# A change to a kernel

A Trainium2 kernel in raw Bass. Each change is traced through the code before it is run; then its result is given, and at the end why.

## The inputs

From the reference program:

~~~python
D_MODEL = 1024
BATCH = 1
SEQ = 512
DEPTH = 2
GRID_W = 64
CTX_LEN = 256
EPS = 1e-6
F32 = jnp.float32
A_HEADS = 4
A_HEAD_DIM = 64
A_WIDTH = A_HEADS * A_HEAD_DIM
A_CHUNK = 128
B_HEADS = 8
B_NOPE = 64
B_ROPE = 32
B_QK = B_NOPE + B_ROPE
B_V = 64
B_WIDTH = B_HEADS * B_V
B_Q_RANK = 256
B_KV_RANK = 128
B_QBLOCK = 128
ROPE_THETA = 10000.0
C_HEADS = 4
C_DK = 64
C_DV = 64
C_KWIDTH = C_HEADS * C_DK
C_WIDTH = C_HEADS * C_DV
C_CHUNK = 64
D_MIX = A_WIDTH + B_WIDTH + C_WIDTH
IN_SPLITS = (A_WIDTH, A_WIDTH, B_Q_RANK, B_KV_RANK, B_ROPE, C_KWIDTH, C_KWIDTH, C_KWIDTH, C_WIDTH, C_WIDTH)
D_IN = sum(IN_SPLITS)
SPLIT_IDX = tuple(sum(IN_SPLITS[:i + 1]) for i in range(len(IN_SPLITS) - 1))
P_HEADS = 8
P_KEY_DIM = 256
P_N_KEYS = 128
P_N_EXPERTS = P_N_KEYS * P_N_KEYS
P_TOPK = 16
P_TOKEN_BLOCK = 128
kernel_name = 'hybrid_dit_gmlp_mla_hgrn2_peer'
_drawn_inputs = setup_inputs
def setup_inputs(seed: int = 0) -> dict:
    key = jax.random.key(seed)
    ks = jax.random.split(key, 26)
    def nrm(k, shape, scale=1.0):
        return jax.random.normal(k, shape, dtype=F32) * scale
    def gain(k, shape):
        return 1.0 + 0.02 * jax.random.normal(k, shape, dtype=F32)
    return {
        'x': nrm(ks[0], (BATCH, SEQ, D_MODEL)),
        'c': nrm(ks[1], (BATCH, D_MODEL)),
        'ctx': nrm(ks[2], (BATCH, CTX_LEN, D_MODEL)),
        'c_ctx': nrm(ks[3], (D_MODEL,)),
        'ln1_w': gain(ks[4], (DEPTH, D_MODEL)),
        'ln2_w': gain(ks[5], (DEPTH, D_MODEL)),
        'w_mod': nrm(ks[6], (DEPTH, D_MODEL, 6 * D_MODEL), 0.5 * D_MODEL ** -0.5),
        'b_mod': nrm(ks[7], (DEPTH, 6 * D_MODEL), 0.02),
        'w_in': nrm(ks[8], (DEPTH, D_MODEL, D_IN), D_MODEL ** -0.5),
        'w_out': nrm(ks[9], (DEPTH, D_MIX, D_MODEL), D_MIX ** -0.5),
        'a_norm_w': gain(ks[10], (DEPTH, A_WIDTH)),
        'a_w_s': nrm(ks[11], (DEPTH, A_HEADS, A_CHUNK, A_CHUNK), A_CHUNK ** -0.5),
        'a_b_s': gain(ks[12], (DEPTH, A_HEADS, A_CHUNK)),
        'b_q_norm_w': gain(ks[13], (DEPTH, B_Q_RANK)),
        'b_w_uq': nrm(ks[14], (DEPTH, B_Q_RANK, B_HEADS * B_QK), B_Q_RANK ** -0.5),
        'b_kv_norm_w': gain(ks[15], (DEPTH, B_KV_RANK)),
        'b_w_ukv': nrm(ks[16], (DEPTH, B_KV_RANK, B_HEADS * (B_NOPE + B_V)), B_KV_RANK ** -0.5),
        'b_q_head_norm_w': gain(ks[17], (DEPTH, B_QK)),
        'b_k_head_norm_w': gain(ks[18], (DEPTH, B_QK)),
        'c_lb_logits': nrm(ks[19], (DEPTH, 2, C_KWIDTH)),
        'c_out_norm_w': gain(ks[20], (DEPTH, C_DV)),
        'p_w_q': nrm(ks[21], (DEPTH, D_MODEL, P_HEADS * P_KEY_DIM), D_MODEL ** -0.5),
        'p_sub_keys': nrm(ks[22], (DEPTH, P_HEADS, 2, P_N_KEYS, P_KEY_DIM // 2), (P_KEY_DIM // 2) ** -0.5),
        'p_u': nrm(ks[23], (DEPTH, P_N_EXPERTS, D_MODEL), D_MODEL ** -0.5),
        'p_v': nrm(ks[24], (DEPTH, P_N_EXPERTS, D_MODEL), 1.0),
    }
def setup_inputs(seed=0):
    import zlib
    import numpy as np
    out = dict(_drawn_inputs(seed))
    spreads = {}
    factors = {'a_norm_w': 2.968,
     'a_b_s': 3.076,
     'b_q_norm_w': 7.634,
     'b_kv_norm_w': 4.848,
     'b_q_head_norm_w': 7.867,
     'b_k_head_norm_w': 6.51,
     'c_out_norm_w': 3.658}
    for name, (base, spread) in spreads.items():
        noise = np.random.default_rng([zlib.crc32(name.encode()), seed]).standard_normal(out[name].shape)
        drawn = base * np.exp(spread * noise) if base else spread * noise
        out[name] = __import__('jax').numpy.asarray(drawn.astype(out[name].dtype))
    for name, factor in factors.items():
        out[name] = (out[name] * factor).astype(out[name].dtype)
    return out
~~~

## The kernel

This version passes the check below. Parts that the changes do not touch are left out, as marked.

~~~python
from collections import defaultdict
from contextlib import ExitStack
import numpy as np
import concourse.bass as bass
from concourse import mybir
P = 128
DEPTH = 2
D = 1024
KD = D // P
NCTX, NLAT = 256, 512
T = NCTX + NLAT
NTT = T // P
# ... lines 13 to 20 left out
LAT, CTX = (NCTX, NLAT, 0), (0, NCTX, 1)
# ... lines 22 to 31 left out
MOD_LATER = DEPTH * MOD_TILES - MOD_FIRST
# ... lines 33 to 35 left out
assert NEXT0[-1] + MOD_NEXT[-1] == DEPTH * MOD_TILES
# ... lines 37 to 39 left out
IN_TILES, OUT_TILES, WQ_TILES, EXPERT_TILES = 18, 8, 16, 256
LAYER_TILES = IN_TILES + OUT_TILES + WQ_TILES + EXPERT_TILES
PLAIN_TILES = IN_TILES + OUT_TILES + WQ_TILES
N_TILES = DEPTH * LAYER_TILES
# ... lines 44 to 57 left out
HALF = P // 2
DENSE = ((NCTX + HALF, NLAT - HALF), (NCTX + P + HALF, NLAT - P - HALF))
GATHERED = (((0, P), (P, P), (NCTX, HALF)), ((NCTX, P), (NCTX + P, HALF)))
PICKS = PH * TOPK
UNITS = tuple(sum(PICKS * n // P for _, n in g) for g in GATHERED)
UNIT0 = (0, UNITS[0])
PAIRS = ((0, 2, 16, 0), (2, 2, 8, 32), (4, 4, 4, 48), (8, 8, 2, 64))
NCAND = 80
RESIDENT = (tuple((k, 0, DENSE[0][1], k, 0) for k in range(KD - 1)),
# ... lines 67 to 72 stand in the diff
def route_order(layer):
    whole = [s // P for s, n in GATHERED[layer] if n == P]
    return whole + list(range(DENSE[layer][0] // P, NTT))
def segs_of(layer, context_too):
    return (LAT, CTX) if context_too or layer < DEPTH - 1 else (LAT,)
class Counts:
# ... lines 79 to 81 left out
    def at(self, sem, count):
        return count if self.i is None else self.i * self.rate[sem] + count
    def upto(self, sem, k=1):
        self.n[sem] += k
        return self.at(sem, self.n[sem])
    def bank(self, sem):
        return self.n[sem] % 4
    def enter(self, i, rate):
        self.i, self.rate, self.entry = i, rate, dict(self.n)
    def leave(self, count):
        for sem in list(self.n):
            gained = self.n[sem] - self.entry.get(sem, 0)
            assert not gained or gained == self.rate.get(sem), (sem, gained, self.rate.get(sem))
            self.n[sem] = self.entry.get(sem, 0) + count * gained
        self.i = None
def build_program(nc, mod_pairs, mod_tiles, tiles, x_in, consts, params, bmod, cond, cond_rows, arow, aws, bw, keys, lblog, rope, expert_pairs, rows0, rows1, gates, out):
# ... lines 98 to 108 left out
    residents_added = semaphore("residents_added")
# ... lines 110 to 117 left out
    y_full = semaphore("y_full")
# ... lines 119 to 122 left out
    tile_passed = semaphore("tile_passed")
# ... lines 124 to 126 left out
    psum_A_free = semaphore("psum_A_free")
    x_landed = semaphore("x_landed")
# ... lines 129 to 131 left out
    dve_chain = semaphore("dve_chain")
# ... lines 133 to 137 left out
    sq_ready = semaphore("sq_ready")
# ... lines 139 to 190 left out
    x_ready = semaphore("x_ready")
    x_added = semaphore("x_added")
# ... lines 193 to 206 left out
    out_stored = semaphore("out_stored")
# ... lines 208 to 214 left out
    xT = place("xT", [P, KD, T])
# ... lines 216 to 224 left out
    mod = place("mod", [P, DEPTH * MOD_TILES, 2])
    modA = place("modA", [P, DEPTH, 2, KD, 2])
    par = place("par", [P, DEPTH, NPAR])
    bm = place("bm", [P, DEPTH * MOD_TILES])
# ... lines 229 to 232 left out
    ident2 = place("ident2", [P, HALF])
    RB = at[0]
    assert RB + 75520 <= nc.sbuf_usable_end, (RB + 75520, nc.sbuf_usable_end)
    def in_r(name, offset, shape, dt=F32):
        assert offset + int(np.prod(shape[1:])) * 4 <= nc.sbuf_usable_end - RB, name
# ... lines 238 to 242 left out
    ident, ones, bones, iota = const(P), const(P), const(P), const(P)
# ... lines 244 to 246 left out
    assert o[0] == CW
# ... lines 248 to 329 left out
    def h_token(j):
        return h_wide[:, :, NCTX:NCTX + HALF] if j == 2 else h_wide[:, 0:KD, j * P:(j + 1) * P]
    def as_h(ap, j):
        return ap.rearrange("p (k t) -> p k t", t=HALF if j == 2 else P)
    def y_token(j):
        return y_last[:] if j == 2 else y_tok[:, :, j * P:(j + 1) * P]
    W_hi, W_lo, gel, g_in, rows = [], [], [], [], []
    for l in range(DEPTH):
# ... lines 338 to 340 left out
                                      (rows, "rows", [P, RINGS[l], 2 * D], F32)):
            bufs.append(in_r("%s%d" % (name, l), at_r, shape, dt))
            at_r += int(np.prod(shape[1:])) * 4
        assert at_r <= 67328
    psV = nc.alloc_psum_tensor("psV", [P, 4, 512], F32)
    psA = nc.alloc_psum_tensor("psA", [P, 4, 512], F32)
    def resident(q):
        return psV[:, q] if q < 4 else psA[:, q - 3]
    def y_bank(j, c):
        return psV[:, 0] if j == 2 else psA[:, 2 * j + c]
    IN0 = [l * LAYER_TILES for l in range(DEPTH)]
    OUT0 = [n + IN_TILES for n in IN0]
    WQ0 = [n + OUT_TILES for n in OUT0]
    EX0 = [n + WQ_TILES for n in WQ0]
    uq = w_uq[:, 0:2048].rearrange("p (k n) -> p k n", k=2)
    ukv = w_uq[:, 2048:3072]
    chunk_f = list(range(NTT))
    chunk_b = [1, 0] + list(range(NTT - 1, 1, -1))
    def recurrence_units(l):
# ... lines 360 to 364 left out
    def tile_row(n):
        l, t = divmod(n, LAYER_TILES)
        assert t < PLAIN_TILES
        return l * PLAIN_TILES + t
    block = sem_ctx.enter_context(nc.Block())
    held = [[] for _ in range(DEPTH)]
    out_full = [[] for _ in range(DEPTH)]
    out_bank = [[] for _ in range(DEPTH)]
    score_full = [[] for _ in range(DEPTH)]
    @block.tensor
    def _(pe):
        seen = Counts()
# ... lines 377 to 379 left out
        def mm(out_, lhsT, rhs, start, stop, last=False):
            ins = nc.tensor.matmul(out_, lhsT, rhs, start=start, stop=stop)
            if passed[0] and not last:
                ins.then_inc(tile_passed, passed[0])
                passed[0] = 0
            return ins
# ... lines 386 to 391 left out
        def three(out_, a_hi, a_lo, b_hi, b_lo, start, stop):
            mm(out_, a_hi, b_hi, start, False)
            mm(out_, a_hi, b_lo, False, False)
            return mm(out_, a_lo, b_hi, False, stop, last=stop)
        def feature_tile(ring, segs, banks=2):
            w = next_tile()
            ps, full, free = (psA, psum_A_full, psum_A_free) if ring == "A" else (psV, psum_V_full, psum_V_free)
            f = seen.bank(free)
            pe.wait_ge(free, seen.upto(free, banks))
            order, ready = fresh[0] or (range(KD), None)
            fresh[0] = None
            for b, (s, n, _) in enumerate(segs):
                for i, c in enumerate(order):
# ... lines 405 to 408 left out
            ins.then_inc(full, banks)
# ... lines 410 to 423 left out
        def sum_rows(segs, matrix, src, steps=1, rows=P):
            f = seen.bank(psum_A_free)
            pe.wait_ge(psum_A_free, seen.upto(psum_A_free, 2))
            for b, (s, n, _) in enumerate(segs):
                for k in range(steps):
                    ins = mm(psA[0:rows, f + b, 0:n], matrix, src(k)[:, s:s + n], k == 0, k == steps - 1,
                             last=k == steps - 1)
            ins.then_inc(psum_A_full, 2)
        def modulation():
            f = seen.bank(psum_V_free)
            pe.wait_ge(psum_V_free, seen.upto(psum_V_free, 4))
            for m in range(PE_SLOTS):
                pe.wait_ge(mod_landed[m], seen.upto(mod_landed[m], 16))
                for j in range(2):
                    for c in range(KD):
                        ins = nc.tensor.matmul(psV[:, f, 4 * m + 2 * j:4 * m + 2 * j + 2], mod_w[m][:, j, c], c_raw[:, c],
                                               start=c == 0, stop=c == KD - 1)
            ins.then_inc(psum_V_full, 4)
        def sum_squares(f, k, segs):
            pe.wait_ge(sq_ready, seen.upto(sq_ready))
            for b, (s, n, _) in enumerate(segs):
                ins = mm(psA[:, f + b, 0:n], ones, sq[:, k % 2, s:s + n], k == 0, k == KD - 1, last=b == len(segs) - 1)
# ... lines 446 to 477 left out
        def gated_mlp(l):
# ... lines 479 to 481 left out
            for hp in range(2):
                f = seen.bank(psum_V_free)
                pe.wait_ge(psum_V_free, seen.upto(psum_V_free, 2))
                for b, (s, n, _) in enumerate(segs):
                    for t in range(n // P):
                        tt = s // P + t
                        for hd in range(2):
                            h = 2 * hp + hd
                            ins = mm(psV[64 * hd:64 * hd + 64, f + b, t * P:(t + 1) * P], av[:, tt, 64 * h:64 * h + 64],
                                     a_wsT[:, h], True, True, last=hd == 1)
                ins.then_inc(psum_V_full, 2)
        def hgrn(l):
# ... lines 494 to 497 left out
            for tt in range(NTT):
                f = seen.bank(psum_A_free)
                pe.wait_ge(psum_A_free, seen.upto(psum_A_free, 2))
                for dt in range(4):
                    ins = nc.tensor.transpose(psA[:, f, dt * P:(dt + 1) * P], lf[:, dt, tt * P:(tt + 1) * P], ident)
# ... lines 503 to 505 left out
            for i in range(NTT - 1):
                f = seen.bank(psum_V_free)
                pe.wait_ge(psum_V_free, seen.upto(psum_V_free, 2))
                for d in range(2):
                    c = (chunk_f, chunk_b)[d][i]
                    for t in range(2):
                        dt = 2 * d + t
                        ins = mm(psV[:, f, dt * P:(dt + 1) * P], khT[:, c, dt], ci[:, c, t * P:(t + 1) * P],
                                 True, True, last=dt == 3)
# ... lines 515 to 517 left out
            def scores(u):
# ... lines 519 to 524 left out
                corners = [(hd, half) for half in range(2) for hd in range(2)]
                rows = [slice(64 * hd, 64 * hd + 64) for hd in range(2)]
                for li in range(1, NLB):
                    for hd, half in corners:
                        mm(psV[rows[half], f + hd, (li - 1) * 64:li * 64], lvl[rows[hd], 0, li, rows[half]],
                           lvl[rows[hd], 1, li, rows[half]], True, True)
                for hd, half in corners:
                    cs = slice(tt * P + 64 * half, tt * P + 64 * half + 64)
                    mm(psV[rows[half], f + hd, 384:448], kk_sum[rows[hd], hp, cs], cq[rows[hd], hp, cs], True, True)
                for hd, half in corners:
                    ins = mm(psV[rows[half], f + hd, 448:512], lvl[rows[hd], 0, 0, rows[half]],
                             lvl[rows[hd], 1, 0, rows[1 - half]], True, True, last=hd == 1 and half == 1)
                ins.then_inc(psum_V_full, 2)
            def output(u, fo):
# ... lines 539 to 541 left out
                o_ = psA[:, fo, t * P:(t + 1) * P]
                ins = mm(o_, states[:, hp, tt], lf[:, hp, own_tokens], True, False, last=True)
                if u + 1 < len(units):
                    ins.then_inc(unit_passed, 1)
                mm(o_, states[:, 2 + hp, tt], lf[:, 2 + hp, own_tokens], False, False)
                pe.wait_ge(psum_V_free, score_full[l][u] + 4)
                corners = [(hd, half) for half in range(2) for hd in range(2)]
                for li in range(NLB):
                    for hd, half in corners:
                        h = 2 * hp + hd
                        hs = slice(64 * half, 64 * half + 64)
                        c0 = t * P + 64 * half
                        mm(psA[64 * hd:64 * hd + 64, fo + half, c0:c0 + 64], ci[hs, tt, h * 64:(h + 1) * 64],
                           attm[hs, u % 2, hd, li], half == 1 and li == 0, half == 1 and li == NLB - 1, last=True)
                for hd, half in corners:
                    h = 2 * hp + hd
                    hs = slice(64 * half, 64 * half + 64)
                    c0 = t * P + 64 * (1 - half)
# ... lines 560 to 580 left out
        def attention(l):
# ... lines 582 to 622 left out
            def turned_scores(h, s, n, j):
                f = seen.bank(psum_A_free)
                pe.wait_ge(psum_A_free, seen.upto(psum_A_free, 2))
                for b in range(2):
                    c = (2 * j + b) * P
                    ins = mm(psA[:, f + b, 0:n], kn[0:BQK + 1, h % 2, c:c + P], qn[0:BQK + 1, h % 2, s:s + n], True, True,
                             last=True)
# ... lines 630 to 646 left out
            for tt in range(NTT):
                f = seen.bank(psum_A_free)
                pe.wait_ge(psum_A_free, seen.upto(psum_A_free, 1))
                mm(psA[:, f, :], bkv[:, tt * P:(tt + 1) * P], ukv[:, 512:1024], True, True, last=True)\
# ... lines 651 to 653 left out
            for h in range(-1, BH):
# ... lines 655 to 673 left out
                if now and context:
                    turned_scores(h, 0, NCTX, 0)
# ... lines 676 to 693 left out
                last = (0, NCTX, 0) if context else (s1, n1, 2)
                if now:
                    values(h, *last, (0,))
                if after:
                    max_rows(h + 1)
                if now:
                    values(h, *last, (1,))
# ... lines 701 to 711 left out
        def route(l):
            segs = segs_of(l, False)
            pe.wait_ge(keys_landed, seen.upto(keys_landed, 16))
            def score(t):
# ... lines 716 to 718 left out
                for b, (s, n, _) in enumerate(segs):
                    for j in range(n // P):
                        ins = mm(psV[:, f + b, j * P:(j + 1) * P], q_hp[:, t % 2, s + j * P:s + (j + 1) * P],
                                 keysT[:, t], True, True, last=(j + 1) * P == n)
# ... lines 723 to 728 left out
            for t0, count in GATHERED[l]:
                f = seen.bank(psum_A_free)
                pe.wait_ge(psum_A_free, seen.upto(psum_A_free, 2))
                for p0 in range(0, P, count):
                    for k in range(KD):
                        o_ = psA[p0:p0 + count, f + k // 4, (k % 4) * P:(k % 4 + 1) * P]
                        mm(o_, h_hi[:, k, t0:t0 + count].bitcast(F32), ident, True, False)
                        ins = mm(o_, h_lo[:, k, t0:t0 + count].bitcast(F32), ident, False, True, last=True)
# ... lines 737 to 739 left out
            for n in range(OUT0[l], EX0[l]):
                seen.n[raw_landed[n % RAW]] += 16
            mod_bank, mod_done = f, [0]
            def modulate(count):
                for i in range(mod_done[0], mod_done[0] + count):
                    mod_tile(psV[:, mod_bank, 2 * i:2 * i + 2], (EX0[l] + i) % RAW)
                mod_done[0] += count
            s0, n0 = DENSE[l]
            for i, tt in enumerate(range(s0 // P, (s0 + n0) // P)):
# ... lines 749 to 752 left out
                for j in range(3):
                    ins = nc.tensor.transpose(psA[:, f, j * P:(j + 1) * P], sel[:, j], ident)
# ... lines 755 to 758 left out
            for n in range(EX0[l], EX0[l] + EXPERT_TILES, 2):
                seen.n[raw_landed[n % RAW]] += 16
        def build_gates(l):
            tb0, tb1 = gate_blocks(l)
            assert not passed[0]
            with pe.Fori(0, (tb1 - tb0) // 2) as i:
                seen.enter(i, {oh_ready: 2 * GROUPS, oh_first: 2 * GROUPS, oh_last: GROUPS, psum_A_free: 2 * GROUPS})
                for g in range(2 * GROUPS):
# ... lines 767 to 772 left out
                    for j in range(4):
                        ins = mm(psA[:, f, j * P:(j + 1) * P], onehot[:, g % 4, 1, j], onehot[:, g % 4, 0, j], True, True,
                                 last=True)
# ... lines 776 to 779 left out
        def experts(l):
# ... lines 781 to 790 left out
            pieces = RESIDENT[l]
            def apply_v(w, c, part, first=False, end=False):
                for i in part:
                    k, a, b, q, c0 = pieces[i]
                    closing = all(p[3] != q for p in pieces[i + 1:])
                    ins = three(resident(q)[:, c0:c0 + b - a], split_hi[:, w, k], split_lo[:, w, k], W_hi[l][:, c, a:b],
                                W_lo[l][:, c, a:b], first and c0 == 0, end and closing)
                    if end and i == len(pieces) - 1:
                        ins.then_inc(resident_full, 1)
            def cycled(w0, w1):
                k = CYCLED[l]
                pe.wait_ge(gelu_ready, seen.at(gelu_ready, seen.n[gelu_ready] + 2))
                for c, w in enumerate((w0, w1)):
# ... lines 804 to 835 left out
            superblock(first=True)
            rate = {hi_done: 4, lo_done: 4, gelu_ready: 2, w_ready: 2, cycled_free: 1}
            with pe.Fori(0, NSUPER - 2) as i:
                seen.enter(i, rate)
                superblock()
            seen.leave(NSUPER - 2)
# ... lines 842 to 859 stand in the diff
        pe.sem_inc(oh_passed, 3)
        pe.sem_inc(acc_free, 1)
        pe.sem_inc(psum_V_free, 4)
        pe.sem_inc(psum_A_free, 4)
        pe.sem_inc(gelu_ready, 2)
        modulation()
        for l in range(DEPTH):
# ... lines 867 to 876 left out
    def _(sp):
        seen = Counts()
# ... lines 879 to 901 left out
        def load_pairs(l, first, end):
            rounds = (end - first) // 2
            with sp.Fori(0, rounds) as i:
                seen.enter(i, {hi_done: 4, lo_done: 4})
                for b in range(2):
                    load_pair(EX0[l] + 2 * (first + b), i * 2 + (l * EXPERT_TILES // 2 + first + b))
            seen.leave(rounds)
            for p in range(first + 2 * rounds, end):
                load_pair(EX0[l] + 2 * p, l * EXPERT_TILES // 2 + p)
        def later_modulation(l, first, count, n0):
            slots = [(n0 + n) % RAW for n in range(RAW)]
            for n, b in enumerate(slots):
# ... lines 914 to 916 left out
            with sp.Fori(0, count // RAW - 1) as i:
                seen.enter(i, {mod_passed: RAW})
                for n, b in enumerate(slots):
                    sp.wait_ge(mod_passed, seen.upto(mod_passed))
                    sp.dma_start(raw[:, b, :], mod_tiles[i * RAW + (first + RAW + n)]).then_inc(raw_landed[b], 16)
            seen.leave(count // RAW - 1)
            for n, b in enumerate(slots):
# ... lines 924 to 926 left out
                elif n % 2:
                    sp.dma_start(raw[:, b - 1:b + 1, :], expert_pairs[l * EXPERT_TILES // 2 + n // 2]).then_inc(raw_landed[b - 1], 16)
# ... lines 929 to 931 left out
        for l in range(DEPTH):
            load_many(done, OUT0[l])
            later_modulation(l, OWN0[l] - MOD_FIRST, MOD_OWN[l], OUT0[l])
            load_many(OUT0[l] + RAW, EX0[l])
            later_modulation(l, NEXT0[l] - MOD_FIRST, MOD_NEXT[l], EX0[l])
            load_pair(EX0[l] + 4, l * EXPERT_TILES // 2 + 2)
# ... lines 938 to 945 left out
            load_pairs(l, 3, EXPERT_TILES // 2)
            done = EX0[l] + EXPERT_TILES
    @block.gpsimd
    def _(pool):
        seen = Counts()
# ... lines 951 to 953 left out
        for k in range(KD):
            pool.dma_start(xT[:, k, :], x_in[:, k, :]).then_inc(x_landed, 16)
# ... lines 956 to 962 left out
        for l in range(DEPTH):
# ... lines 964 to 967 left out
            for u, (hp, _, tt, _) in enumerate(recurrence_units(l)):
# ... lines 969 to 974 left out
                for li, m in enumerate(LEVELS):
# ... lines 976 to 990 left out
            def first_one_hots(i, last):
                for g in range(2 * GROUPS):
                    pool.wait_ge(oh_passed, seen.at(oh_passed, base + g - 2 + (2 * GROUPS * steps if last else 0)))
                    pool.wait_ge(pool_chain, seen.upto(pool_chain))
                    if not last:
# ... lines 996 to 1013 left out
            def gather(u):
# ... lines 1015 to 1017 left out
                if u == last * PICKS:
# ... lines 1019 to 1024 left out
            pool.wait_ge(picked, seen.upto(picked, len(GATHERED[l])))
            last = len(GATHERED[l]) - 1
            cols = slice(last * PICKS, last * PICKS + HALF)
            pool.dma_start(pick_i[HALF:P, cols], spare_i[0:HALF]).then_inc(pick_moved, 16)
            pool.dma_start(pick_g[HALF:P, cols], spare_g[0:HALF]).then_inc(pick_moved, 16)
            share = UNITS[l] // NSUPER
            for s in range(NSUPER):
                for u in range(s * share, (s + 1) * share):
                    gather(u)
# ... lines 1034 to 1044 stand in the diff
        seen.n[psum_A_free] = 4
        A = nc.scalar.activation
        splits = [0]
        def split_to(end):
            while splits[0] < end:
                n = splits[0]
                splits[0] += 1
                if n % LAYER_TILES < PLAIN_TILES or n % 2 == 0:
                    act.wait_ge(raw_landed[n % RAW], seen.upto(raw_landed[n % RAW], 16))
                if n >= SPLIT:
                    act.wait_ge(tile_passed, seen.at(tile_passed, n - SPLIT + 1))
                A(split_hi[:, n % SPLIT].rearrange("p k n -> p (k n)"), raw[:, n % RAW, :], ACT.Copy).then_inc(hi_done, 1)
                act.wait_ge(hi_done, seen.upto(hi_done))
        def pair(f):
            return psA[:, f:f + 2, :].rearrange("p b n -> p (b n)")
        def square(k, t0):
            if k >= 2:
                act.wait_ge(sq_used, seen.upto(sq_used))
            A(sq[:, k % 2, t0:T], xT[:, k, t0:T], ACT.Square).then_inc(sq_ready, 1)
            act.wait_ge(sq_ready, seen.upto(sq_ready))
        def norm(l, which):
            segs = segs_of(l, which == 0)
# ... lines 1067 to 1072 stand in the diff
            for b, (s, n, _) in enumerate(segs):
                ins = A(root[:, s:s + n], psA[:, f + b, 0:n], ACT.Ln, bias=EPS_COL, scale=1.0 / D)
            ins.then_inc(psum_A_free, 2)
            act.wait_ge(psum_A_free, seen.upto(psum_A_free, 2))
            A(root[:, t0:T], root[:, t0:T], ACT.Exp, scale=-0.5).then_inc(root_ready, 1)
            act.wait_ge(root_ready, seen.upto(root_ready))
            for k in range(KD):
                act.wait_ge(tmp_ready, seen.upto(tmp_ready))
                for s, n, j in segs:
                    shift = mod[:, l * 48 + which * 24 + k, j:j + 1]
# ... lines 1083 to 1085 left out
                if l == 0 and which == 0 and k == 3:
                    split_to(1)
        def copy_pair(f, segs, fn, dst, rows=slice(0, P), src_rows=None, **kw):
            src_rows = src_rows or rows
            for b, (s, n, _) in enumerate(segs):
# ... lines 1091 to 1098 left out
        def in_projection(l):
            own = segs_of(l, False)
            both = segs_of(l, True)
            for p in range(IN_TILES):
                split_to(min(IN0[l] + p + 4, OUT0[l]))
# ... lines 1104 to 1148 left out
            banks = []
            for t in range(2):
                banks.append(seen.bank(psum_A_full))
                act.wait_ge(psum_A_full, seen.upto(psum_A_full, 2))
            for t in range(2):
                copy_pair(banks[t], own, ACT.Copy, au[:, t]).then_inc(psum_A_free, 2)
                act.wait_ge(psum_A_free, seen.upto(psum_A_free, 2))
            for t in range(2):
                f, full = held[l][2 * t:2 * t + 2]
                act.wait_ge(psum_V_full, full)
                for b, (s, n, _) in enumerate(own):
                    ins = A(cg[:, t, s:s + n], psV[:, f + b, 0:n], ACT.Silu)
# ... lines 1161 to 1163 left out
        def latent_root(j, segs, width):
# ... lines 1165 to 1167 left out
            for b, (s, n, _) in enumerate(segs):
# ... lines 1169 to 1183 left out
        def hgrn(l):
# ... lines 1185 to 1190 left out
            for d, part in enumerate((cb_f, cb_b)):
# ... lines 1192 to 1203 left out
            for u, (hp, s, tt, end) in enumerate(units):
# ... lines 1205 to 1209 left out
        def attention(l):
# ... lines 1211 to 1215 left out
            def project_q(h):
# ... lines 1217 to 1220 left out
                for b, (s, n, _) in enumerate(own):
# ... lines 1222 to 1226 left out
            def project_k(h):
                f = seen.bank(psum_A_full)
                act.wait_ge(psum_A_full, seen.upto(psum_A_full, 2))
                for b, (s, n, _) in enumerate(both):
# ... lines 1231 to 1235 left out
            def roots(hp=None):
                f = seen.bank(psum_A_full)
                act.wait_ge(psum_A_full, seen.upto(psum_A_full, 2))
                for b, (s, n, _) in enumerate(own):
# ... lines 1240 to 1244 left out
                for b, (s, n, _) in enumerate(both):
# ... lines 1246 to 1248 left out
                if hp is not None:
# ... lines 1250 to 1253 left out
                    for b, (s, n, _) in enumerate(own):
# ... lines 1255 to 1283 left out
            def take_out(h):
# ... lines 1285 to 1289 left out
                for b, (s, n, _) in enumerate(own):
                    A(sums[r, h // 2 % 2, s:s + n], psV[others, b, 0:n], ACT.Copy)
                    ins = A(mixF[r, 2 + h // 2, s:s + n], psV[r, b, 0:n], ACT.Copy)
# ... lines 1293 to 1309 left out
            for h in range(-1, BH):
# ... lines 1311 to 1319 left out
                if now:
                    exponent(NLAT)
                    if len(own) > 1:
                        exponent(NCTX)
# ... lines 1324 to 1336 left out
            split_to(OUT0[l] + 1)
            take_out(BH - 1)
            split_to(OUT0[l] + 2)
# ... lines 1340 to 1345 left out
        def route(l):
            segs = segs_of(l, False)
            for t in range(WQ_TILES):
                split_to(min(WQ0[l] + t + 3, EX0[l]))
# ... lines 1350 to 1354 left out
            for j in range(len(GATHERED[l])):
# ... lines 1356 to 1374 left out
            split_to(EX0[l] + 2)
        def build_gates(l):
# ... lines 1377 to 1385 left out
            def move_gates(i, count):
                for b in range(2):
                    act.wait_ge(g_stored[b], seen.at(g_stored[b], seen.n[g_stored[b]]))
                    seen.n[g_stored[b]] += 16
                    for g in range(b * GROUPS, (b + 1) * GROUPS):
                        helps = g % 2 == 0 and g < count
# ... lines 1392 to 1412 left out
        def experts(l):
# ... lines 1414 to 1419 left out
            def high(c, s):
                act.wait_ge(product_ready, seen.upto(product_ready))
                if s:
                    act.wait_ge(tile_passed, EX0[l] + 4 * s + 1 + c)
                A(W_hi[l][:, c], gel[l][:, c], ACT.Copy).then_inc(whi_ready, 1)
            unit = [0]
            def weigh(count):
                for _ in range(count):
                    u = unit[0]
                    unit[0] += 1
                    if u == (len(GATHERED[l]) - 1) * PICKS:
# ... lines 1431 to 1438 left out
            end = EX0[l] + EXPERT_TILES
            share = UNITS[l] // NSUPER
            split_to(EX0[l] + 4)
            for c in range(2):
                gelu(c, 0)
                split_to(EX0[l] + 5 + c)
                high(c, 0)
            spread = ((1, 1, 1, 1, 1), (0, 1, 1, 0, 1))[l]
            for s in range(NSUPER):
                base = EX0[l] + 4 * s + 6
                for c in range(2):
# ... lines 1450 to 1452 left out
                    split_to(min(base + c + 1, end))
                    weigh(spread[1] if c == 0 else 0)
                for c in range(2):
                    split_to(min(base + c + 3, end))
# ... lines 1457 to 1459 left out
            assert unit[0] == UNITS[l]
            split_to(min(EX0[l] + EXPERT_TILES + 2, N_TILES))
# ... lines 1462 to 1468 left out
        act.wait_ge(cond_landed, 16)
        A(cond_r[:], cond_r[:], ACT.Silu).then_inc(cond_rows_ready, 1)
        act.wait_ge(cond_rows_ready, 1)
        act.wait_ge(mod_ready, seen.upto(mod_ready))
        A(lb[:, 3:5, :], lb[:, 3:5, :], ACT.Exp).then_inc(lb_exp, 1)
        act.wait_ge(lb_exp, seen.upto(lb_exp))
# ... lines 1475 to 1482 stand in the diff
            attention(l)
            for t in range(OUT_TILES):
                split_to(OUT0[l] + t + 3)
                act.wait_ge(x_added, seen.upto(x_added))
                square(t, T0[0])
            act.wait_ge(x_ready, seen.upto(x_ready))
# ... lines 1489 to 1493 left out
    def _(dve):
        seen = Counts()
        seen.n[psum_V_free] = 4
# ... lines 1497 to 1509 left out
        def split_to(end):
            while splits[0] < end:
                split_one()
        def norm(l, which):
            segs = segs_of(l, which == 0)
            t0 = segs[-1][0]
            dve.wait_ge(root_ready, seen.upto(root_ready))
            def lo(k):
                dve.wait_ge(hhi_ready, seen.upto(hhi_ready))
                for s, n, j in segs:
                    shift = mod[:, l * 48 + which * 24 + k, j:j + 1]
# ... lines 1521 to 1524 left out
            for k in range(KD):
                if l == 0 and which == 0 and k == 5:
                    split_to(1)
                for s, n, j in segs:
                    ins = V.scalar_tensor_tensor(tmp[:, k % 2, s:s + n], xT[:, k, s:s + n],
                                                 modA[:, l, which, k, j:j + 1], root[:, s:s + n], ALU.mult, ALU.mult)
# ... lines 1531 to 1535 left out
        def log_forget(l):
            dve.wait_ge(gate_raw, seen.upto(gate_raw))
            if l == DEPTH - 1:
# ... lines 1539 to 1591 left out
        def in_projection(l):
            for p in range(IN_TILES):
                split_to(min(IN0[l] + p + 4, OUT0[l]))
# ... lines 1595 to 1608 left out
        def gated_mlp(l):
            segs = segs_of(l, False)
            for hp in range(2):
                f = seen.bank(psum_V_full)
                dve.wait_ge(psum_V_full, seen.upto(psum_V_full, 2))
                for b, (s, n, _) in enumerate(segs):
                    ins = V.tensor_tensor(mixF[:, hp, s:s + n].rearrange("p (t c) -> p t c", c=P),
                                          psV[:, f + b, 0:n].rearrange("p (t c) -> p t c", c=P),
# ... lines 1617 to 1621 left out
        def hgrn(l):
            own = segs_of(l, False)
            units = recurrence_units(l)
            def log_decays(u):
# ... lines 1626 to 1630 left out
                for li, m in enumerate(LEVELS):
# ... lines 1632 to 1656 left out
            for i in range(NTT - 1):
                f = seen.bank(psum_V_full)
                dve.wait_ge(psum_V_full, seen.upto(psum_V_full, 2))
                for d in range(2):
                    order = chunk_f if d == 0 else chunk_b
                    c, nxt = order[i], order[i + 1]
                    for t in range(2):
                        dt = 2 * d + t
                        for r in (slice(0, 64), slice(64, 128)):
                            ins = V.scalar_tensor_tensor(
                                states[r, dt, nxt, r], states[r, dt, c, r], small[r, 52 + 6 * dt + c:53 + 6 * dt + c],
                                psV[r, f, dt * P + r.start:dt * P + r.stop], ALU.mult, ALU.add)
# ... lines 1669 to 1671 left out
            def decayed(u):
                hp, _, tt, _ = units[u]
                lvl = lvls[u % 3]
                c0 = tt * P
# ... lines 1676 to 1691 left out
            def collect(u):
# ... lines 1693 to 1699 left out
                o_ = mixF[:, 6 + hp, s:s + n]
                V.tensor_copy(o_, psA[:, f, 0:n]).then_inc(dve_chain, 1)
                dve.wait_ge(dve_chain, seen.upto(dve_chain))
                V.tensor_tensor(o_, o_, psA[:, f + 1, 0:n], ALU.add).then_inc(psum_A_free, 2)
# ... lines 1704 to 1718 left out
        def attention(l):
# ... lines 1720 to 1765 left out
            def divide(hp):
# ... lines 1767 to 1770 left out
                o_ = mixF[:, 2 + hp, t0:T]
                V.tensor_tensor(o_, o_, total, ALU.mult).then_inc(pair_divided, 1)
# ... lines 1773 to 1835 left out
        def add_gated(l, part, k, f, segs, banks=2):
# ... lines 1837 to 1839 left out
            ins.then_inc(psum_V_free, banks)
            dve.wait_ge(psum_V_free, seen.upto(psum_V_free, banks))
        def x_signal():
            dve.sem_inc(x_ready, 1)
        def route(l):
# ... lines 1845 to 1872 left out
            for tt in route_order(l):
# ... lines 1874 to 1939 left out
                starts = [t0 // P for t0, _ in GATHERED[l]]
                if tt in starts:
                    j = starts.index(tt)
                    count = GATHERED[l][j][1]
                    half = slice(0, count)
                    h1 = PH * count // P
                    for part, (i_, g_) in enumerate(((pick_i[half, j * PICKS:j * PICKS + count], pick_g[half, j * PICKS:j * PICKS + count]),
                                                     (spare_i[half], spare_g[half]))[0:P // count]):
                        c0 = slice(part * count, (part + 1) * count)
                        hs = slice(part * h1, (part + 1) * h1)
                        V.scalar_tensor_tensor(i_, sel[half, 0, c0], float(NK), sel[half, 1, c0], ALU.mult, ALU.add)
                        ins = V.tensor_tensor(g_.rearrange("p (h k) -> p h k", h=h1), best[half, hs],
                                              small[half, 136 + hs.start:136 + hs.stop].unsqueeze(2).broadcast_to([count, h1, TOPK]), ALU.mult)
# ... lines 1953 to 1962 left out
            V.tensor_tensor(mod[:, n, :], psV[:, f, 0:2 * MOD_NEXT[l]].rearrange("p (n j) -> p n j", j=2),
# ... lines 1964 to 1967 left out
            split_to(EX0[l] + 2)
# ... lines 1969 to 1985 left out
        def experts(l):
# ... lines 1987 to 1999 left out
            def add_chunk(ps, k, a, b):
                return V.scalar_tensor_tensor(xT[:, k, s0 + a:s0 + b], ps, mod[:, l * 48 + 40 + k, 0:1],
                                              xT[:, k, s0 + a:s0 + b], ALU.mult, ALU.add)
# ... lines 2003 to 2008 left out
            def accumulate(u):
                j, first = pick(l, u)
                row = rows[l][:, u % RINGS[l], D:2 * D].rearrange("p (k t) -> p k t", t=P)
                y_ = y_token(j)
                dve.wait_ge(pick_gated, UNIT0[l] + u + 1)
                if first:
                    ins = V.tensor_scalar(y_, row, pick_w[:, u:u + 1], None, ALU.mult)
                else:
                    dve.wait_ge(row_used, UNIT0[l] + u)
                    ins = V.scalar_tensor_tensor(y_, row, pick_w[:, u:u + 1], y_, ALU.mult, ALU.add)
                ins.then_inc(row_used, 1)
            def row_work(count):
                for _ in range(count):
# ... lines 2022 to 2029 left out
            end = EX0[l] + EXPERT_TILES
            dve.wait_ge(htok_ready, seen.upto(htok_ready))
            split_to(EX0[l] + 4)
            for c in range(2):
                product(c, 0)
                split_to(EX0[l] + 5 + c)
                low(c, 0)
            spread = ((2, 2, 2, 2, 2), (1, 1, 1, 1, 2))[l]
            for s in range(NSUPER):
                base = EX0[l] + 4 * s + 6
# ... lines 2040 to 2042 left out
                split_to(min(base + 1, end))
# ... lines 2044 to 2046 left out
                split_to(min(base + 2, end))
                row_work(spread[2])
                if CYCLED[l] is not None:
                    dve.wait_ge(cycled_full, seen.upto(cycled_full))
                    add_chunk(psA[:, 0, 0:n], CYCLED[l], 0, n).then_inc(cycled_free, 1)
                for c in range(2):
                    split_to(min(base + c + 3, end))
                    if s + 1 < NSUPER:
# ... lines 2055 to 2079 stand in the diff
        V.tensor_tensor(ident2[:], ident[:, 0:HALF], ident[:, HALF:P], ALU.add)
        V.memset(small[:, 151:152], BQK * EPS).then_inc(dve_chain, 1)
        dve.wait_ge(dve_chain, seen.upto(dve_chain))
        V.tensor_tensor(lb[:, 2, :], lb[:, 0, :], lb[:, 1, :], ALU.max).then_inc(dve_chain, 1)
        dve.wait_ge(dve_chain, seen.upto(dve_chain))
        V.tensor_tensor(lb[:, 3, :], lb[:, 0, :], lb[:, 2, :], ALU.subtract)
        V.tensor_tensor(lb[:, 4, :], lb[:, 1, :], lb[:, 2, :], ALU.subtract).then_inc(dve_chain, 1)
# ... lines 2087 to 2104 left out
        V.tensor_tensor(mod[:, 0:n, :], psV[:, f, 0:2 * n].rearrange("p (n j) -> p n j", j=2),
# ... lines 2106 to 2122 left out
        dve.wait_ge(x_landed, 16 * KD)
        for l in range(DEPTH):
# ... lines 2125 to 2130 left out
            for t in range(OUT_TILES):
                split_to(OUT0[l] + t + 3)
# ... lines 2133 to 2135 left out
                dve.sem_inc(x_added, 1)
# ... lines 2137 to 2143 left out
def shape_constants():
    p = np.arange(P)
    ident = np.eye(P)
# ... lines 2147 to 2152 left out
    for li, m in enumerate(LEVELS[1:]):
# ... lines 2154 to 2165 left out
    rope[:, :, 0, :NCTX] = 1.0
    rope[:, :, 0, NCTX:] = np.cos(ang)[:, None]
    rope[:, :, 1, NCTX:] = (np.sin(ang) * sign)[:, None]
    parts = [ident, ones, bones, iota, iota16, masks.reshape(P, -1), resets]
# ... lines 2170 to 2175 left out
def kernel(x, c, ctx, c_ctx, ln1_w, ln2_w, w_mod, b_mod, w_in, w_out, a_norm_w, a_w_s, a_b_s,
# ... lines 2177 to 2191 left out
    tiles = np.empty((DEPTH * PLAIN_TILES, P, D), np.float32)
    expert_pairs = np.empty((DEPTH * EXPERT_TILES // 2, P, 2, D), np.float32)
# ... lines 2194 to 2198 left out
    for l in range(DEPTH):
# ... lines 2200 to 2204 left out
        block = expert_pairs[l * EXPERT_TILES // 2:(l + 1) * EXPERT_TILES // 2]
# ... lines 2206 to 2211 left out
    assert at == DEPTH * PLAIN_TILES
    mods = np.concatenate([tiles_of(w_mod[l]) for l in range(DEPTH)])
    mod_tiles = mods[MOD_FIRST:]
    turned = np.concatenate([w_mod[l].T.reshape(MOD_TILES, P, D) for l in range(DEPTH)])
# ... lines 2216 to 2222 left out
    params = np.zeros((P, DEPTH, NPAR), np.float32)
    for l in range(DEPTH):
# ... lines 2225 to 2234 left out
    lblog = columns(c_lb_logits).reshape(P, DEPTH, 4)
    bias = np.repeat(a_b_s.reshape(DEPTH, 2, 2, 1, P), 64, axis=3).reshape(DEPTH, 2, P, P).transpose(0, 2, 1, 3)
    arow = np.concatenate([bias.reshape(DEPTH, P, 256), np.broadcast_to(a_norm_w[:, None, :], (DEPTH, P, 256))], axis=2)
    aws = a_w_s.transpose(0, 3, 1, 2)
    uq = b_w_uq.reshape(DEPTH, 2, P, BH, BQK).transpose(0, 2, 1, 3, 4)
    uq = np.concatenate([uq, uq[..., 64:][..., partner]], axis=-1)
    ukv = b_w_ukv.reshape(DEPTH, P, BH, BN + BV)
    bw = np.concatenate([uq.reshape(DEPTH, P, 2048),
                         ukv[..., :BN].reshape(DEPTH, P, 512), ukv[..., BN:].reshape(DEPTH, P, 512)], axis=2)
    keys = p_sub_keys.reshape(DEPTH, WQ_TILES, NK, P).transpose(0, 3, 1, 2)
# ... lines 2245 to 2257 left out
~~~

## The check

Each version is built for the chip and then run in the instruction-level simulator with its race detector on. The run must end, and the outputs must be finite and agree with the reference within bounds. A version can fail by a data race, a semaphore race, a deadlock, NaN or inf, wrong values, a read of memory that it has not written, or a refusal by the build. The simulator fills memory that was never written with NaN and refuses most reads of bytes that still belong to an earlier tile. The race detector takes semaphore waits and drains, with what follows from them, as order. Queue order serves between TensorE's matmuls and transposes, except in the row-tile case below; on another engine it does not order a compute instruction's write after an earlier compute instruction's read, whatever the distance. It also counts as data races, when nothing orders them, two engines on one PSUM bank and 32-partition quadrant, reads included; two matmuls from different row tiles of one tiling mode into one bank and quadrant; and two Pool instructions in which different Q7 cores both read or both write the same 16 partitions, the cores being counted from each operand's start partition. A wait on an engine's compute instruction covers its earlier compute instructions. Most reads of SBUF or PSUM bytes last written under another tensor's name are refused, padding included.

## Change 1, to the kernel above

~~~diff
--- before.py
+++ after.py
@@ -67,6 +67,7 @@
             tuple((k, 0, DENSE[1][1], k, 0) for k in range(KD - 1)) +
             ((KD - 1, 0, 192, 0, 320), (KD - 1, 192, 320, 1, 320)))
 CYCLED = (KD - 1, None)
+DRAIN = ((0, 5), (4, 6), (1, 2, 3))
 def gate_blocks(layer):
     s, n = DENSE[layer]
     return s // TB, (s + n) // TB
@@ -842,18 +843,22 @@
             tile_n[0] = EX0[l] + EXPERT_TILES - 2
             superblock(end=True)
             pe.wait_ge(y_ready, seen.upto(y_ready))
-            pe.wait_ge(residents_added, seen.upto(residents_added))
             if CYCLED[l] is not None:
                 pe.wait_ge(cycled_free, seen.upto(cycled_free))
-            for j, (_, count) in enumerate(GATHERED[l]):
-                for k in range(KD):
-                    y_ = y_token(j)[:, k]
-                    c0 = k * count
-                    o_ = y_bank(j, c0 // 512)[:, c0 % 512:c0 % 512 + count]
-                    if count == P:
-                        ins = nc.tensor.transpose(o_, y_, ident)
-                    else:
-                        ins = mm(o_, y_, ident2[:], True, True, last=True)
+            short = [j for j, (_, count) in enumerate(GATHERED[l]) if count < P]
+            whole = [j for j, (_, count) in enumerate(GATHERED[l]) if count == P]
+            def turn(j, k):
+                count = GATHERED[l][j][1]
+                c0 = k * count
+                o_ = y_bank(j, c0 // 512)[:, c0 % 512:c0 % 512 + count]
+                if count == P:
+                    return nc.tensor.transpose(o_, y_token(j)[:, k], ident)
+                return mm(o_, y_token(j)[:, k], ident2[:], True, True, last=True)
+            for half in range(2):
+                pe.wait_ge(residents_added, seen.upto(residents_added))
+                todo = [(j, k) for j in short for k in range(KD) if half == 0]
+                for j, k in todo + [(j, k) for j in whole for k in range(4 * half, 4 * half + 4)]:
+                    ins = turn(j, k)
                 ins.then_inc(y_full, 1)
         pe.wait_ge(small_landed, 16 * 5)
         pe.wait_ge(cond_ready, seen.upto(cond_ready))
@@ -1034,11 +1039,13 @@
                 pool.wait_ge(w_ready, seen.upto(w_ready, 2))
                 if s % 2 and s // 2 + 2 < NQUAD:
                     load_gates(s // 2 + 2)
-            pool.wait_ge(x_ready, 3 + 2 * l)
             if l + 1 < DEPTH:
+                pool.wait_ge(x_ready, 3 + 2 * l)
                 a_weights(l + 1)
-        pool.dma_start(out, xT[:, :, NCTX:T]).then_inc(out_stored, 16)
-        pool.wait_ge(out_stored, 16)
+        for k in range(KD):
+            pool.wait_ge(x_added, (2 * DEPTH - 1) * KD + k + 1)
+            pool.dma_start(out[:, k], xT[:, k, NCTX:T]).then_inc(out_stored, 16)
+        pool.wait_ge(out_stored, 16 * KD)
     @block.scalar
     def _(act):
         seen = Counts()
@@ -1067,6 +1074,8 @@
             t0 = segs[-1][0]
             if which == 0:
                 for k in range(KD):
+                    if l:
+                        act.wait_ge(x_added, seen.upto(x_added))
                     square(k, t0)
             f = seen.bank(psum_A_full)
             act.wait_ge(psum_A_full, seen.upto(psum_A_full, 2))
@@ -1475,8 +1484,11 @@
         T0 = [0]
         for l in range(DEPTH):
             T0[0] = segs_of(l, False)[-1][0]
-            act.wait_ge(x_ready, seen.upto(x_ready))
-            act.wait_ge(x_landed, 16 * KD)
+            if l:
+                seen.n[x_ready] += 1
+            else:
+                act.wait_ge(x_ready, seen.upto(x_ready))
+                act.wait_ge(x_landed, 16 * KD)
             norm(l, 0)
             in_projection(l)
             hgrn(l)
@@ -2055,25 +2067,28 @@
                         low(c, s + 1)
                     row_work(spread[3 + c])
             assert unit[0] == 2 * UNITS[l]
-            split_to(min(EX0[l] + EXPERT_TILES + 2, N_TILES))
             dve.wait_ge(row_used, UNIT0[l] + UNITS[l])
             dve.sem_inc(y_ready, 1)
             if CYCLED[l] is not None:
                 dve.wait_ge(cycled_free, NSUPER)
             dve.wait_ge(resident_full, seen.upto(resident_full))
-            for k, a, b, q, c0 in RESIDENT[l]:
-                ins = add_chunk(resident(q)[:, c0:c0 + b - a], k, a, b)
-            ins.then_inc(residents_added, 1)
-            for j, (t0, count) in enumerate(GATHERED[l]):
-                dve.wait_ge(y_full, seen.upto(y_full))
-                which = 0 if t0 >= NCTX else 1
-                for k in range(KD):
+            for i, banks in enumerate(DRAIN):
+                for q in banks:
+                    for k, a, b, _, c0 in [p for p in RESIDENT[l] if p[3] == q]:
+                        ins = add_chunk(resident(q)[:, c0:c0 + b - a], k, a, b)
+                if i < 2:
+                    ins.then_inc(residents_added, 1)
+            for k in range(KD):
+                if k % 4 == 0:
+                    dve.wait_ge(y_full, seen.upto(y_full))
+                for j, (t0, count) in enumerate(GATHERED[l]):
+                    which = 0 if t0 >= NCTX else 1
                     c0 = k * count
                     ins = V.scalar_tensor_tensor(xT[:, k, t0:t0 + count], y_bank(j, c0 // 512)[:, c0 % 512:c0 % 512 + count],
                                                  mod[:, l * 48 + 40 + k, which:which + 1], xT[:, k, t0:t0 + count],
                                                  ALU.mult, ALU.add)
-            ins.then_inc(dve_chain, 1)
-            dve.wait_ge(dve_chain, seen.upto(dve_chain))
+                ins.then_inc(x_added, 1)
+            split_to(min(EX0[l] + EXPERT_TILES + 2, N_TILES))
         dve.sem_inc(x_ready, 1)
         dve.wait_ge(small_landed, 16 * 5)
         V.memset(small[:, 150:151], EPS)
~~~

### Trace

1. Hunks in order.
 - `DRAIN = ((0, 5), (4, 6), (1, 2, 3))`: a drain order for the seven resident banks.
 - PE tail of an expert layer: two halves, each waiting one more `residents_added`, each raising `y_full`; it reads `y_token`, writes `y_bank`.
 - Pool: the `x_ready` wait is now only before `a_weights(l + 1)`; the output goes out as eight DMAs, each behind an `x_added` count.
 - ACT `norm`: for `which == 0` and `l > 0`, each `square(k, t0)` waits for one `x_added`.
 - ACT main loop: for `l > 0` the `x_ready` wait becomes `seen.n[x_ready] += 1`.
 - DVE tail: drains by group with two `residents_added`, goes k-major over the y adds, raises `x_added` per k, drops the `dve_chain` increment and wait, and moves `split_to` to the end.

2. Drain against y banks, layer 0. `resident(q)` gives psV0..3 for q 0..3 and psA1, psA2, psA3 for q 4, 5, 6. Group one (0, 5) frees psV0 and psA2. Half 0 writes j=2 for all k (c0 = 0, 64, ..., 448, all in psV0), then j=0 and j=1 for k 0..3 (c0 = 0..384): psA0 and psA2. psA0 is the cycled bank, covered by `pe.wait_ge(cycled_free, ...)`. Group two frees psA1 and psA3; half 1 writes k 4..7 (c0 = 512..896) into psA1 and psA3. Meanwhile DVE drains psV1..3. No overlap here.

3. The same in layer 1. GATHERED[1] has j=0 whole and j=1 of 64. Half 0 writes j=1 into psA2 and j=0 k 0..3 into psA0; half 1 writes psA1. RESIDENT[1] puts pieces of k=7 into banks 0 and 1 at column 320; the filter on `p[3] == q` picks them up, and q 0..6 all occur in DRAIN. psA0 holds no resident there. This closes.

4. Counts. `residents_added`: two increments and two waits per layer. `y_full`: two from PE, and DVE waits at k=0 and k=4. In layer 0, k=0..3 needs j=0,1 in psA0/psA2 and j=2 in psV0: all in half 0. k=4 needs psA1, psA3 and psV0, present after half 1. PE matmuls complete in program order, as the Trainium skill's TensorE page states, so the increment on the last one covers the half. While PE writes psA1/psA3 in half 1, DVE reads psA0, psA2, psV0. No conflict inside the tail.

5. Do the x_added totals fit? Out-projection raises 8 per layer and the expert tail 8: layer 0 gives 8 and 16, layer 1 gives 24 and 32. Pool waits (2*2-1)*8 + k + 1 = 25..32. ACT takes 1..8 in the first out-projection, 9..16 in norm(1, 0), 17..24 in the second out-projection. Consistent. `out_stored` reaches 16 * 8 = 128 and the wait is 128. `xT[:, k, NCTX:T]` is [128, 512], matching `out[:, k]`.

6. Does the moved `split_to` deadlock? DVE's last splits are tiles EX0+256 and EX0+257, needed by the next in-projection. ACT reaches its own split of them without a printed wait on DVE's tail. PE wants the low parts only after the norm. No cycle shows.

7. xT values. Chunk k of xT gets its residents before any y add, the cycled chunk before `cycled_free` NSUPER, and the y adds in iteration k. The x_added increment rides on the last j; earlier DVE instructions are covered by a wait on it. Square(k) reads only chunk k. This closes for xT.

8. Which orderings did the removed `x_ready` wait carry besides xT? Before, DVE finished all y adds, waited on `dve_chain`, then signalled; ACT waited; only then came the first square, and PE's `sum_squares` waits on `sq_ready`. So no matmul of the new norm could reach PSUM until DVE had finished reading the y banks. That is gone for layer 1.

9. Walk of the handover from layer 0 to 1. DVE finishes k=0 (j=0 psA0, j=1 psA2, j=2 psV0) and raises `x_added` to 9. ACT passes its wait and runs square(0) over t0 = 0 to 768, raising `sq_ready`. PE passes `pe.wait_ge(sq_ready, seen.upto(sq_ready))` and issues `mm(psA[:, f + b, 0:n], ones, sq[:, k % 2, s:s + n], k == 0, ...)` for b = 0, 1 (LAT 512 columns, CTX 256). `bank` gives a slot in 0..3 and pairs take f = 0 or 2, so the targets are psA0/psA1 or psA2/psA3.

10. Meanwhile DVE has k=1..7 left. k=1..3 read psA0 and psA2; k=4..7 read psA1 and psA3. Either value of f hits banks still being read, all four quadrants. The matmul with start set also overwrites columns 0..511, so y values for later k would be lost.

11. Is there another order? `psum_A_free` is the natural guard. The norm's PE opening is left out, but its wait can only hold this back if someone releases the count after the y reads. The whole DVE tail after `assert unit[0] == 2 * UNITS[l]` is printed: apart from `split_to`, whose `split_one` is left out, it raises `residents_added`, `y_ready` and `x_added`, never `psum_A_free`. ACT's printed releases follow its own reads, not DVE's y reads. `x_added` 9 orders only k=0. The DVE `x_signal` would come after the tail, but ACT no longer waits for it; a PE wait on it could stand only in omitted lines, and the change adds none.

12. Would timing hide it? An ACTIVATE of 768 elements costs about 0.8 us by the Trainium skill's ScalarE page; DVE has 21 ops left, each with its fixed cost, so several microseconds. PE arrives in the middle. The detector flags a bank and quadrant touched unordered by two engines, reads included.

13. The out-projection uses the same per-chunk scheme without harm: its `add_gated` releases `psum_V_free`, so DVE reads psV while the squares accumulate in psA. In the expert tail both are in psA.

14. A lesser question: half 1's reads of `y_tok` k 4..7 can now run beside ACT's square(0) into `sq`; whether those share bytes lies in omitted placement lines. Undecided and not needed. The x_ready signal without the `dve_chain` wait serves only Pool's weight load and later counts; `split_to` precedes it, and its waits are left out.

15. Weighing. Bank use within the tail, the counts and the output DMAs hold. The fault met first is PE's sum of squares for layer 1 writing psA while DVE still reads y sums from all four psA banks, with no printed wait between. The remaining doubt is an omitted PE wait. Forecast: a data race, as a PSUM bank conflict.

Verdict before the run: it fails with a data race (chance of passing: 20 in 100).

### Result

The version failed with a data race.

~~~text
PsumBankConflict: PSUM bank conflict (core 0): PE WRITE(psA) and the earlier DVE READ(psA) both use PSUM bank 4, partitions 0-31, and nothing orders them: the earlier instruction is DVE instruction #3655 and engine PE is only synchronized with DVE instructions through #3648.
Prior Instruction I-27144 : DVE TensorScalarPtr out=[dt.float32@xT_49_set+2304:[[6144, 128], [1, 128]]] in=[dt.float32@psA_set+384:[[2048, 128], [1, 128]], dt.float32@mod_56_set+87:[[192, 128], [1, 1]], dt.float32@xT_49_set+2304:[[6144, 128], [1, 128]]] op0=AluOpType.mult reverse0=False op1=AluOpType.add reverse1=False apply_transpose=False is_tensor_scalar_addr=False is_scalar_tensor_tensor=True is_tensor_tensor_scan=False negate_second_output=False 
Current Instruction I-5072 :  PE Matmult wait:S[sq_ready]>=17 out=[dt.float32@psA_set:[[2048, 128], [1, 512]]] in=[dt.float32@sq_76_set+256:[[1536, 128], [1, 512]], dt.float32@cst_55_set+128:[[1809, 128], [1, 128]]] start_tensor_calc=True stop_tensor_calc=False tile_size=(128, 128) tile_position=(0, 0)  update:S[tile_passed]++1
~~~

## Trying a fix

Steps 9 to 11 found it: PE's `sq_ready` >= 17 matmul writes psA bank 0 (bank 4), while DVE #3655 reads y at k=3; #3648 is k=0's `x_added`. Moving y off psA0/psA1 keeps the overlap. ACT also takes `y_full`, for step 14's doubt.

~~~diff
--- before.py
+++ after.py
@@ -68,5 +68,5 @@
             ((KD - 1, 0, 192, 0, 320), (KD - 1, 192, 320, 1, 320)))
 CYCLED = (KD - 1, None)
-DRAIN = ((0, 5), (4, 6), (1, 2, 3))
+DRAIN = ((0, 1, 3), (2, 6), (4, 5))
 def gate_blocks(layer):
     s, n = DENSE[layer]
@@ -349,5 +349,5 @@
         return psV[:, q] if q < 4 else psA[:, q - 3]
     def y_bank(j, c):
-        return psV[:, 0] if j == 2 else psA[:, 2 * j + c]
+        return psA[:, 3] if (j, c) == (1, 1) else psV[:, (1 + c, 3, 0)[j]]
     IN0 = [l * LAYER_TILES for l in range(DEPTH)]
     OUT0 = [n + IN_TILES for n in IN0]
@@ -1486,4 +1486,5 @@
             T0[0] = segs_of(l, False)[-1][0]
             if l:
+                act.wait_ge(y_full, 2 * l)
                 seen.n[x_ready] += 1
             else:
~~~

The sums use psA0 and psA1, drained before `x_added` 9; y uses psV0 to psV3 and psA3, each drained before its half. Later PE writes likely follow `sq_ready` 24, hence all y reads. `y_full` reaches 2 before layer 1. The remaining risks are sharing in left-out placement lines, a left-out use of psV before the sums, and an ordering that the removed `x_ready` wait carried. These weigh less than the closed bank conflict. Chance of passing: 77 in 100.

The patched version passed the check.

The run confirms the bank move and the new `DRAIN` together; the patched version was not run on a chip. The moved banks cure the fault. The `y_full` wait guesses at left-out placement lines, adds order whose need no run shows and was not tested alone. It could not have cured the fault alone: `y_full` follows PE's writes of y, not DVE's later reads. It also narrows the overlap: `square(0)` can no longer run beside half 1, but the squares can still overlap the later y adds. That no left-out PE line touches the moved banks too early rests on the run alone.

## Why change 1 failed

The rule is in the message and in the Trainium skill's PSUM page: two engines on one bank and quadrant at once collide, reads included. Before the change, ACT's `x_ready` wait, behind DVE's `dve_chain` wait, protected these lines. A start matmul could also overwrite sums still unread, so a chip would be harmed where the accesses overlap or the matmul comes first (not run).

The trace in hindsight. The forecast before the run was right. Steps 9 and 10 decided it: `x_added` at 9 frees the first square while 21 of 24 y adds remain, and either value of f hits a psA bank still being read. Step 11 rested on PE's left-out norm opening and on the unseen place of `x_signal`; the message, which finds nothing that orders the two accesses, settles that no wait there helped. On step 14's doubt, the patched version's `y_full` wait puts half 1's `y_tok` reads before the squares, so its pass does not show whether those bytes are shared.

To carry over. When one wait for a whole phase is split into per-chunk signals, list every buffer the old wait guarded besides the chunked data, here the PSUM banks the producer is still reading for later chunks, and check that each is still ordered against, or disjoint from, what the released engine and the engines behind it touch (for PSUM by bank and quadrant, reads included).
